# A change to a kernel

A Trainium2 kernel in raw Bass. Each change is traced through the code before it is run; then its result is given, and at the end why.

## The inputs

From the reference program:

~~~python
D_MODEL = 1024
BATCH = 1
SEQ = 256
DEPTH = 1
MLA_HEADS = 8
QK_NOPE_DIM = 64
QK_ROPE_DIM = 32
QK_HEAD_DIM = QK_NOPE_DIM + QK_ROPE_DIM
V_HEAD_DIM = 64
Q_LORA_RANK = 256
KV_LORA_RANK = 128
ROPE_THETA = 10000.0
Q_BLOCK = 128
MLA_OUT = MLA_HEADS * V_HEAD_DIM
MLA_IN = Q_LORA_RANK + KV_LORA_RANK + QK_ROPE_DIM
RWKV_HEADS = 8
RWKV_HEAD_DIM = 64
RWKV_DIM = RWKV_HEADS * RWKV_HEAD_DIM
DECAY_LORA = 64
ICLR_LORA = 64
VRES_LORA = 32
GATE_LORA = 128
RWKV_GN_EPS = 64e-5
RWKV_IN = 3 * RWKV_DIM + DECAY_LORA + ICLR_LORA + GATE_LORA
N_IN = MLA_IN + RWKV_IN
MIX_DIM = MLA_OUT + RWKV_DIM
N_EXPERTS = 32
TOP_K = 4
D_FF_EXPERT = D_MODEL
SWIGLU_LIMIT = 7.0
SWIGLU_ALPHA = 1.702
EXPERT_BLOCK = 128
DEEPNORM_ALPHA = (2 * DEPTH) ** 0.25
DEEPNORM_BETA = (8 * DEPTH) ** -0.25
LN_EPS = 1e-5
RMS_EPS = 1e-6
DEPTH_2 = 2
D_MIX = D_MODEL
HEAD_DIM = 64
FOX_WIDTH = D_MIX // 4
DIL_WIDTH = D_MIX // 4
HGRN_WIDTH = D_MIX // 2
FOX_HEADS = FOX_WIDTH // HEAD_DIM
HGRN_EXPAND = 128
def setup_inputs(seed=0):
    out = dict(first_inputs(seed))
    for name, value in second_inputs(seed + 1).items():
        if name != "x":
            out[name + "_2"] = value
    return out
def setup_inputs(seed=0):
    import zlib
    import numpy as np
    out = dict(_drawn_inputs(seed))
    spreads = {}
    factors = {'q_norm_g': 3.226,
     'kv_norm_g': 3.079,
     'mla_out_g': 2.913,
     'rwkv_w2': 4.918,
     'rwkv_a2': 3.145,
     'rwkv_k_k': 5.948,
     'rwkv_k_a': 5.257,
     'rwkv_gn_g': 4.098,
     'rwkv_gn_b': 4.517,
     'router_b': 3.451,
     'exp_b1': 7.83,
     'exp_b2': 5.177,
     'ffn1_norm_2': 4.718,
     'mix_norm_2': 4.033,
     'hgrn_lower_bounds_2': 32.443,
     'hgrn_out_norm_2': 24.764,
     'ffn2_norm_2': 5.658,
     'final_norm_2': 8.212}
    for name, (base, spread) in spreads.items():
        noise = np.random.default_rng([zlib.crc32(name.encode()), seed]).standard_normal(out[name].shape)
        drawn = base * np.exp(spread * noise) if base else spread * noise
        out[name] = jnp.asarray(drawn.astype(out[name].dtype))
    for name, factor in factors.items():
        out[name] = (out[name] * factor).astype(out[name].dtype)
    return out
~~~

## The kernel

This version passes the check below. Parts that the changes do not touch are left out, as marked.

~~~python
from contextlib import ExitStack
import numpy as np
import concourse.bass as bass
from concourse import mybir
ALU = mybir.AluOpType
ACT = mybir.ActivationFunctionType
F32 = mybir.dt.float32
F32R = mybir.dt.float32r
I32 = mybir.dt.int32
U8 = mybir.dt.uint8
AX_X = mybir.AxisListType.X
P = 128
T = 256
TT = T // P
D = 1024
DC = D // P
ALPHA = 2.0 ** 0.25
HEADS = 8
NOPE, ROPE, VDIM = 64, 32, 64
QK = NOPE + ROPE
QLORA, KVLORA = 256, 128
RW = 512
HP = RW // P
# ... lines 24 to 27 left out
E = 32
# ... lines 29 to 36 left out
RING = 12
RING2 = 4
SLOT = 2048
ADA_UNITS, IN_UNITS = 24, 8
# ... lines 41 to 44 left out
ADA_THIRD = ADA_UNITS // 3
ORDER = ([("ada0", n, n) for n in range(ADA_THIRD)] + [("in", n, (8 + n) % RING) for n in range(IN_UNITS)]
         + [("ada1", n, (n + 4) % 8) for n in range(ADA_THIRD)] + [("ada2", n, (n + 4) % 8) for n in range(ADA_THIRD)]
         + [("wo", n, slot) for n, slot in enumerate(WO_SLOTS)])
UNIT = {(kind, n): u for u, (kind, n, _) in enumerate(ORDER)}
SLOT_OF = [slot for _, _, slot in ORDER]
U_EXP = len(ORDER)
SCRATCH = 8
# ... lines 53 to 60 left out
PI_3 = float(np.float32(TWO_PI - PI_1 - PI_2))
ROUND = 1.5 * 2.0 ** 23
NEG = -1.0e30
ABSENT = -3.0e38
TAKEN = -3.3e38
H_ON_ACT = 5
X_ON_POOL = 5
def shape_constants():
    i = np.arange(P)
    f = np.float32
    base, rwkv = {}, {}
    base["ident"] = np.eye(P)
    base["ones"] = np.ones((P, P))
# ... lines 74 to 90 left out
        sel[h, h] = 1
        sel[32 + h, h] = 1
# ... lines 93 to 99 stand in the diff
    col[QK:, 0] = np.stack([-inv, inv], 1).reshape(-1)
    base["freq_mla"] = col
    inv = (np.float32(500000.0) ** (-np.arange(0, 16, 2, dtype=f) / f(16))).astype(f)
# ... lines 103 to 109 left out
    row, col = i[:, None] % CH, np.arange(CH)[None]
# ... lines 111 to 122 left out
    at, where = 0, {}
    for name, a in parts.items():
        where[name] = (at, a.shape[1])
# ... lines 126 to 128 left out
BASE_AT, BASE_N = columns(BASE_PARTS)
# ... lines 130 to 137 left out
    at, out = base, {}
# ... lines 139 to 146 left out
class Steps:
    def __init__(self, engine, sem, own):
        self.engine, self.sem, self.own, self.count = engine, sem, own, {}
    def tell(self, ins, name):
        self.count[name] = self.count.get(name, 0) + 1
        ins.then_inc(self.sem(name), 1)
    def step(self, ins, name=None):
        name = name or self.own
        self.tell(ins, name)
        self.engine.wait_ge(self.sem(name), self.count[name])
# ... lines 157 to 162 left out
        self.block = self.nc.Block()
        self.block.__enter__()
        return self
    def sem(self, name):
        return self.pool[self.names.setdefault(name, len(self.names))]
# ... lines 168 to 174 left out
def build(nc, A, out, stop=None):
    with ExitStack() as ctx:
        names = {}
        def sb(name, shape, dt=F32, where=ctx, align=32):
            names[name] = names.get(name, 0) + 1
            if names[name] > 1:
                name = f"{name}_{names[name]}"
            return where.enter_context(nc.sbuf_tensor(name, shape, dt, align_bytes=align))
        xT = sb("xT", [P, DC, T])
        hT = sb("hT", [P, DC, T])
        base = sb("base", [P, BASE_N])
# ... lines 186 to 188 left out
        ring = sb("ring", [P, RING, SLOT], where=to_experts, align=1024)
        bank = [ctx.enter_context(nc.psum_tensor(f"bank{i}", [P, 512], F32)) for i in range(8)]
# ... lines 191 to 196 left out
        used = ctx.enter_context(nc.semaphore("ring_units_used"))
# ... lines 198 to 202 left out
        ident, ones, heads64 = const("ident"), const("ones"), const("heads64")
        def par(name, c=0, n=1):
            return params[:, AT[name] + c:AT[name] + c + n]
        def slot3(k, c):
            return ring[:, k, :].rearrange("p (c n) -> p c n", c=c)
        def load_unit(sp, kind, n, src, c=None):
            u = UNIT[(kind, n)]
            if released_before(u):
                sp.wait_ge(used, released_before(u))
            slot = SLOT_OF[u]
            sp.dma_start(slot3(slot, c) if c else ring[:, slot, :], src).then_inc(loaded[slot], 16)
# ... lines 214 to 220 left out
        def sum_ada(pe, third, b, units=range(ADA_THIRD)):
            for n in units:
                unit_ready(pe, f"ada{third}", n)
                for j in range(4):
                    ins = nc.tensor.matmul(b[32 * j:32 * j + 32, :], c_wide[:, n, :], ring[:, unit_slot(f"ada{third}", n), 512 * j:512 * j + 512],
                                           start=(n == 0), stop=(n == ADA_THIRD - 1), skip_group_check=True)
                ins.then_inc(used, 1)
            return ins
# ... lines 229 to 235 left out
            return w[:, c0:c0 + n].rearrange("(c p) n -> p c n", p=P)
        block1 = ctx.enter_context(ExitStack())
# ... lines 238 to 243 stand in the diff
        mla = block1.enter_context(ExitStack())
        q_lat = sb("q_lat", [P, 2, T], where=mla)
# ... lines 246 to 248 left out
        tab = sb("tab", [P, 4, T], where=mla)
        w_uk = sb("w_uk", [P, HEADS * NOPE], where=mla)
        w_uv = sb("w_uv", [P, HEADS * VDIM], where=mla)
        own_rows, partner_rows, turn_rows = slice(NOPE, QK), slice(QK, P), slice(NOPE, P)
# ... lines 253 to 268 left out
        q_all, tmp = (ring[:, SCRATCH + 2 * j, :].rearrange("p (h t) -> p h t", t=T) for j in range(2))
        k_all = ring[0:QK, SCRATCH + 1, :].rearrange("p (h t) -> p h t", t=T)
        with ExitStack() as c1, Stage(nc, pool) as S:
# ... lines 272 to 289 left out
            roots = sb("latent_roots", [P, 2, T], where=c1)
# ... lines 291 to 379 left out
            def _(dve):
# ... lines 381 to 408 left out
                dst, bias = mod_third(0)
# ... lines 410 to 453 left out
            def _(pe):
                pe.wait_ge(sem("base_loaded"), 16)
                pe.wait_ge(sem("rows_loaded"), 16)
                nc.tensor.transpose(bank[1][:, 0:N_B], rows[0:N_B, 1, :], ident[0:N_B, 0:N_B]).then_inc(sem("params_turned"), 1)
                nc.tensor.transpose(bank[0][:, 0:N_A], rows[0:N_A, 0, :], ident[0:N_A, 0:N_A]).then_inc(sem("params_turned"), 1)
# ... lines 459 to 471 left out
                for n in range(N_TILES):
# ... lines 473 to 475 left out
                    if n == 6:
# ... lines 477 to 479 left out
                        nc.tensor.matmul(bank[6][:, T:2 * T], ones, squares[:, 2, :], start=True, stop=True).then_inc(sem("latent_sums"), 1)
                    for k, (w, h) in enumerate(parts_of([part[:, n % 3, :, :] for part in w_parts], h_parts)):
                        for c in range(DC):
# ... lines 483 to 485 left out
                            if k == 0 and c == 0 and n >= 4 and n % 2 == 0:
                                ins.then_inc(used, 1)
                    ins.then_inc(sem("tile_ready"), 1)
                pe.wait_ge(sem("tile_ready"), N_TILES)
                pe.sem_inc(used, 1)
        if stop == "inproj":
            return
# ... lines 493 to 499 stand in the diff
                    if h >= 2:
                        pe.wait_ge(sem("masked"), h - 1)
# ... lines 502 to 504 left out
                def turn(h):
                    pe.wait_ge(sem("probs_scaled"), h + 1)
                    if h >= 2:
                        pe.wait_ge(sem("turned_taken"), h - 1)
# ... lines 509 to 511 left out
                def values(h):
                    pe.wait_ge(sem("turned_taken"), h + 1)
                    if h >= 4 and h % 2 == 0:
                        pe.wait_ge(sem("out_taken"), h // 2 - 1)
                    o = bank[4 + h // 2 % 2][64 * (h % 2):64 * (h % 2) + 64, :]
                    nc.tensor.matmul(o[:, 0:T], v(h, 0), S.turned[:, h % 2, 0:T], start=True, stop=False, skip_group_check=True)
                    nc.tensor.matmul(o[:, P:T], v(h, 1), S.turned[:, h % 2, T:T + P], start=False, stop=True,
                                     skip_group_check=True).then_inc(sem("out_ready"), 1)
# ... lines 520 to 522 left out
                for h in range(n):
                    if h + 2 < n:
                        scores(h + 2)
# ... lines 526 to 531 stand in the diff
                def soften(h):
                    b = h % 2
# ... lines 534 to 536 left out
                    st.step(nc.vector.tensor_tensor(S.masked[:, b, :], bank[b][:, 0:3 * P], mask, ALU.add), "masked")
# ... lines 538 to 551 left out
                    st.tell(nc.vector.tensor_copy(dst(pair), bank[4 + pair % 2][:, 0:T]), "out_taken")
# ... lines 553 to 563 left out
            def scalar(act, st, S, after_two):
                sem = S.sem
                def exps(h):
# ... lines 567 to 570 left out
                    for a in range(TT):
                        at = slice(AT_KEYS[a], AT_KEYS[a] + KEYS[a])
                        st.tell(nc.scalar.activation(S.probs[:, b, at], S.masked[:, b, at], ACT.Exp, bias=S.shift[:, b, a:a + 1],
                                                     scale=scale, accum_out=S.den[:, b, a:a + 1]), "probs_ready")
# ... lines 575 to 586 left out
            S.masked = sb("masked", [P, 2, 3 * P], where=where)
            S.probs = sb("probs", [P, 2, 3 * P], where=where)
            S.turned = sb("turned", [P, 2, 3 * P], where=where)
            S.peak = sb("peak", [P, 2, TT], where=where)
            S.shift = sb("shift", [P, 2, TT], where=where)
            S.den = sb("den", [P, 2, TT], where=where)
# ... lines 593 to 600 stand in the diff
            PAIRS = HEADS // 2
            def heads_of(i):
                return slice(2 * i, 2 * i + 2)
# ... lines 604 to 606 left out
            def _(sp):
                sp.dma_start(lora[0:64, :], A["rwkv_w2"][0]).then_inc(recurrence_in, 16)
                sp.dma_start(lora[64:128, :], A["rwkv_a2"][0]).then_inc(recurrence_in, 16)
                sp.dma_start(g2[:, :], A["rwkv_g2"][0]).then_inc(recurrence_in, 16)
            @S.block.tensor
            def _(pe):
                def pair(i):
                    if i >= 2:
                        pe.wait_ge(sem("q_taken"), i - 1)
# ... lines 616 to 625 left out
                def other_pairs():
                    for i in range(2, PAIRS):
                        pair(i)
                    for a in range(TT):
                        nc.tensor.matmul(bank[2 + a][:, :], kv_lat[:, P * a:P * a + P], w_uv[:, :], start=True, stop=True).then_inc(sem("v_ready"), 1)
                def before_turns():
# ... lines 632 to 639 stand in the diff
                att_pe(pe, S,
# ... lines 641 to 656 stand in the diff
                def take(i):
                    act.wait_ge(sem("q_ready"), i + 1)
                    st.tell(nc.scalar.activation(q_all[:, heads_of(i), :], pairs_of(bank[6 + i % 2][:, :]), ACT.Copy), "q_taken")
                    act.wait_ge(sem("k_ready"), i + 1)
                    st.tell(nc.scalar.activation(k_all[0:NOPE, heads_of(i), :], pairs_of(bank[4 + i % 2][0:NOPE, :]), ACT.Copy), "k_taken")
# ... lines 662 to 681 stand in the diff
                def rotate(i):
                    dve.wait_ge(sem("q_taken"), i + 1)
                    own, partner, turned = (b[r, heads_of(i), :] for b, r in ((q_all, own_rows), (q_all, partner_rows), (tmp, own_rows)))
                    nc.vector.tensor_tensor(turned, partner, tab[partner_rows, 3:4, :].to_broadcast([ROPE, 2, T]), ALU.mult)
# ... lines 686 to 706 stand in the diff
        rwkv = block1.enter_context(ExitStack())
        rc = sb("rwkv_const", [P, RWKV_N], where=rwkv)
# ... lines 709 to 724 left out
        with ExitStack() as c4, Stage(nc, pool) as S:
            sem = S.sem
            sig, csum, iclr, e2, e0, e1, kk, sq = ring_scratch
# ... lines 728 to 730 left out
            def _(sp):
                sp.dma_start(rc[:, :], A["const_rwkv"]).then_inc(sem("const_loaded"), 16)
                sp.dma_start(wo_first[:, :, :], wo_rows(0)).then_inc(wo_first_loaded, 16)
                for n in range(ADA_THIRD):
                    load_ada(sp, 2, n)
            @S.block.tensor
            def _(pe):
# ... lines 738 to 741 left out
                for m in range(HP):
                    nc.tensor.matmul(bank[2 + m // 2][:, T * (m % 2):T * (m % 2) + T], lora[64:128, P * m:P * m + P], ps[64:128, 12, :],
                                     start=True, stop=True).then_inc(sem("iclr_ready"), 1)
                for m in range(HP):
# ... lines 746 to 752 stand in the diff
                    ins = nc.tensor.matmul(bank[4 + j][:, :], heads64, sq[:, 512 * j:512 * j + 512], start=True, stop=True)
                ins.then_inc(sem("bonus_ready"), 1)
# ... lines 755 to 757 left out
                for which, src, need in order:
# ... lines 759 to 769 left out
                    if which == 3:
                        pe.wait_ge(sem("mod_rows_ready"), 1)
# ... lines 772 to 777 stand in the diff
                for m in range(HP):
                    act.wait_ge(sem("decay_ready"), m // 2 * 2 + 2)
                    ins = nc.scalar.activation(sig[:, T * m:T * m + T], bank[m // 2][:, T * (m % 2):T * (m % 2) + T], ACT.Sigmoid,
                                               bias=par("rwkv_w0", m))
                st.tell(ins, "acts_done")
                for m in range(HP):
                    act.wait_ge(sem("iclr_ready"), m // 2 * 2 + 2)
                    ins = nc.scalar.activation(iclr[:, T * m:T * m + T], bank[2 + m // 2][:, T * (m % 2):T * (m % 2) + T], ACT.Sigmoid,
                                               bias=par("rwkv_a0", m))
                st.tell(ins, "acts_done")
                act.wait_ge(sem("gate_ready"), 1)
# ... lines 789 to 795 stand in the diff
                st.tell(nc.scalar.activation(e2, csum, ACT.Exp, scale=EXP_M05), "exps")
                st.tell(nc.scalar.activation(e0, e0, ACT.Exp, scale=-EXP_M05), "exps")
                for n in range(8):
                    which = (3, 0, 1, 2)[n // 2]
                    act.wait_ge(sem("nat_ready"), n + 1)
                    st.tell(nc.scalar.activation(nat[:, which, n % 2, :], bank[n % 4][:, :], ACT.Copy), "nat_taken")
# ... lines 802 to 810 stand in the diff
                st.step(nc.vector.tensor_tensor(e0, csum, sig, ALU.subtract), "csum_ready")
                dve.wait_ge(sem("acts_done"), 2)
# ... lines 813 to 830 left out
                dst, bias = mod_third(1)
# ... lines 832 to 836 left out
        with ExitStack() as c5, Stage(nc, pool) as S:
# ... lines 838 to 863 left out
            def _(sp):
                sp.wait_ge(sem("ta_ready"), 1)
                load_unit(sp, "wo", 0, wo_rows(1), 2)
                for n in range(8):
                    k = (n + 4) % 8
                    sp.wait_ge(used, UNIT[("ada2", n)] + 1)
                    sp.dma_start(ring[:, k, :], A["exp_w1"][0, 0, P * k:P * k + P, :]).then_inc(loaded[k], 16)
            @S.block.gpsimd
            def _(gps):
                gps.wait_ge(sem("low_ready"), 2)
                for n, b in enumerate(LEVELS):
                    for q in range(2):
                        if n:
                            gps.wait_ge(sem("x_ready"), 2 * (n - 1) + q + 1)
                        nc.gpsimd.tensor_tensor(low_b[:, 8 * q:8 * q + 8, :], low[:, 8 * q:8 * q + 8, :],
                                                rconst(f"lower{b}").unsqueeze(1).to_broadcast([P, 8, CH]), ALU.mult
                                                ).then_inc(sem("low_b_ready"), 1)
# ... lines 881 to 1081 left out
            def _(dve):
# ... lines 1083 to 1100 left out
                    st.step(nc.vector.tensor_tensor(inv_t[:, part, :], inv_t[:, part, :], eight("same"), ALU.add), "inv_ready")
# ... lines 1102 to 1104 left out
                    st.step(nc.vector.tensor_tensor(inv[:, part, :], inv[:, part, :], eight("same"), ALU.add), "inv_grown")
# ... lines 1106 to 1140 left out
                dst, bias = mod_third(2)
# ... lines 1142 to 1147 left out
        with ExitStack() as c6, Stage(nc, pool) as S:
            sem = S.sem
            o = hT[:, 4:8, :]
            sq = sb("sq", [P, HP, T], where=c6)
# ... lines 1152 to 1154 left out
            def _(sp):
                for n in (1, 2):
                    load_unit(sp, "wo", n, wo_rows(n + 1), 2)
# ... lines 1158 to 1179 left out
                    pe.wait_ge(sem("roots"), j + 1)
# ... lines 1181 to 1183 left out
            def _(act):
                for j in range(2):
                    act.wait_ge(sem("centered"), j + 1)
                    nc.scalar.activation(square_pairs[j], pairs[j], ACT.Square).then_inc(sem("squares"), 1)
                for j in range(2):
                    act.wait_ge(sem("vars"), j + 1)
                    nc.scalar.activation(square_pairs[j], bank[6 + j][:, :], ACT.Sqrt, bias=64e-5, scale=1.0 / 64).then_inc(sem("roots"), 1)
            @S.block.vector
            def _(dve):
                st = Steps(dve, sem, "dve_step")
                for j in range(2):
                    dve.wait_ge(sem("means"), j + 1)
                    st.tell(nc.vector.scalar_tensor_tensor(pairs[j], bank[4 + j][:, :], -1.0 / 64, pairs[j], ALU.mult, ALU.add), "centered")
                for j in range(2):
                    dve.wait_ge(sem("squares"), j + 1)
                    st.step(nc.vector.tensor_tensor(pairs[j], pairs[j], flat(gate[:, 2 * j:2 * j + 2, :]), ALU.mult))
                for j in range(2):
                    dve.wait_ge(sem("roots"), j + 1)
                    st.step(nc.vector.reciprocal(square_pairs[j], square_pairs[j]))
                    st.step(nc.vector.tensor_tensor(pairs[j], pairs[j], square_pairs[j], ALU.mult))
                    nc.vector.tensor_tensor(pairs[j], pairs[j], flat(bonus[:, 2 * j:2 * j + 2, :]), ALU.add)
# ... lines 1205 to 1208 left out
        def layer_norm(S, x, root, sq, banks, total=None):
            sem = S.sem
            mean, var = bank[banks[0]][:, 0:T], bank[banks[1]][:, 0:T]
            def tensor(pe):
                if total is not None:
                    pe.wait_ge(sem("x_added"), 1)
                    nc.tensor.matmul(mean, ones, total, start=True, stop=True).then_inc(sem("mean_ready"), 1)
# ... lines 1216 to 1225 left out
            def scalar(act):
                for j in range(4):
                    act.wait_ge(sem("centered"), j + 1)
                    nc.scalar.activation(sq[:, 2 * j:2 * j + 2, :], x[:, 2 * j:2 * j + 2, :], ACT.Square).then_inc(sem("squares"), 1)
                act.wait_ge(sem("var_ready"), 1)
                nc.scalar.activation(root, var, ACT.Sqrt, bias=1e-5, scale=1.0 / D).then_inc(sem("root_ready"), 1)
# ... lines 1232 to 1249 left out
        with ExitStack() as c7, Stage(nc, pool) as S:
            sem = S.sem
            sq = h_nat[:, :, :].rearrange("p a (c t) -> p (a c) t", t=T)
            root = sb("root", [P, T], where=c7)
# ... lines 1254 to 1257 left out
            x_gain = sb("x_gain", [P, 2, DC], where=c7)
# ... lines 1259 to 1261 left out
            work = sb("work", [P, TT, E], where=c7)
            chosen = sb("chosen", [P, TT, E], F32R, where=c7)
            chosen_f = chosen[:, :, :].bitcast(F32)
            top = sb("top", [P, TT, 8], where=c7)
            total_gate = sb("total_gate", [P, TT], where=c7)
            most = sb("most", [P, 4], where=c7)
            limits = sb("limits", [P, 3], where=c7)
            first_exp = sb("first_exp", [P, 1], where=c7)
            before_r = sb("before_r", [P, P], F32R, where=c7)
            ones_r = sb("ones_r", [P, P], F32R, where=c7)
            b = sb("b", [P, F_E + D // 2], where=c7)
            ln_pe, ln_act, ln_dve = layer_norm(S, xT, root[:, :], sq, (2, 3), total[:, :])
            @S.block.sync
            def _(sp):
                sp.wait_ge(sem("b_loaded"), 128)
                for k in range(8):
                    sp.dma_start(ring_odd[:, k, :], A["exp_w1"][0, 1, P * k:P * k + P, :]).then_inc(loaded_odd[k], 16)
                for n in (2, 3, 0, 1):
                    if 8 + n in WO_SLOTS:
                        sp.wait_ge(used, UNIT[("wo", WO_SLOTS.index(8 + n))] + 1)
                    sp.dma_start(slot3(8 + n, 2), A["exp_w2"][0, 0, T * n:T * n + T, :].rearrange("(x p) n -> p x n", p=P)
                                 ).then_inc(loaded[8 + n], 16)
            @S.block.tensor
            def _(pe):
# ... lines 1286 to 1294 left out
                pe.sem_inc(used, 2)
# ... lines 1296 to 1304 left out
                for c in range(DC):
                    if c < H_ON_ACT:
                        pe.wait_ge(sem("h_ready"), c + 1)
                    else:
                        pe.wait_ge(sem("h_ready_dve"), c - H_ON_ACT + 1)
# ... lines 1310 to 1322 left out
                nc.tensor.matmul(bank[5][:, E:2 * E], before_r[:, :], chosen[:, 1, :], start=True, stop=False)
                nc.tensor.matmul(bank[5][:, E:2 * E], ones_r[:, :], chosen[:, 0, :], start=False, stop=True)
                nc.tensor.matmul(bank[5][:, 2 * E:3 * E], ones_r[:, :], chosen[:, 0, :], start=True, stop=False)
                nc.tensor.matmul(bank[5][:, 2 * E:3 * E], ones_r[:, :], chosen[:, 1, :], start=False, stop=True).then_inc(sem("ranks_ready"), 1)
            @S.block.gpsimd
            def _(gps):
                gps.wait_ge(sem("x_gain_ready"), 1)
                for c in range(X_ON_POOL):
                    gps.wait_ge(sem("h_ready"), c + 1)
                    nc.gpsimd.tensor_scalar(xT[:, c, :], xT[:, c, :], x_gain[:, 0, c:c + 1], x_gain[:, 1, c:c + 1], ALU.mult, ALU.add)
            @S.block.scalar
            def _(act):
                act.dma_start(w_r[:, :, :], A["router_w"][0].rearrange("(c p) e -> p c e", p=P)).then_inc(sem("router_loaded"), 16)
                act.dma_start(b_r[:, :], A["router_b"].to_broadcast([P, E])).then_inc(sem("router_loaded"), 16)
# ... lines 1337 to 1341 left out
                for j in range(2):
                    nc.scalar.activation(xT[:, 4 * j:4 * j + 4, :], xT[:, 4 * j:4 * j + 4, :], ACT.Copy, scale=ALPHA).then_inc(sem("x_scaled"), 1)
                nc.scalar.activation(before_r[:, :], const("before"), ACT.Copy)
                nc.scalar.activation(ones_r[:, :], ones, ACT.Copy).then_inc(sem("rank_parts"), 1)
                act.wait_ge(sem("b_loaded"), 128)
                nc.scalar.activation(b_parts[:, :], b[:, :], ACT.Copy).then_inc(sem("b_rounded"), 1)
                ln_act(act)
                nc.scalar.activation(first_exp[:, :], ones[:, 0:1], ACT.Exp)
                act.wait_ge(sem("h_gain_ready"), 1)
                for c in range(H_ON_ACT):
                    act.wait_ge(sem("scaled"), c // 2 + 1)
                    nc.scalar.activation(hT[:, c, :], xT[:, c, :], ACT.Identity, bias=h_gain[:, 1, c:c + 1], scale=h_gain[:, 0, c:c + 1]).then_inc(sem("h_ready"), 1)
                act.wait_ge(sem("groups_ready"), 1)
                nc.scalar.activation(groups[:, :], bank[4][:, 0:T], ACT.Copy).then_inc(sem("groups_taken"), 1)
                for n in range(4):
                    if n == 3:
                        act.wait_ge(sem("shifted_logits"), 1)
                        nc.scalar.activation(work[:, :, :], work[:, :, :], ACT.Exp).then_inc(sem("exp_ready"), 1)
                    act.wait_ge(sem("h_turned"), n + 1)
                    nc.scalar.activation(h_nat[:, n // 2, 512 * (n % 2):512 * (n % 2) + 512], bank[n % 2][:, :], ACT.Copy).then_inc(sem("h_turned_taken"), 1)
                act.wait_ge(sem("x_gain_ready"), 1)
                for c in range(X_ON_POOL, DC):
                    act.wait_ge(sem("h_ready_dve"), c - H_ON_ACT + 1)
                    nc.scalar.activation(xT[:, c, :], xT[:, c, :], ACT.Identity, bias=x_gain[:, 1, c:c + 1], scale=x_gain[:, 0, c:c + 1])
            @S.block.vector
            def _(dve):
                st = Steps(dve, sem, "dve_step")
                nc.vector.tensor_tensor(h_gain[:, 0, :], par("ln1_g", 0, DC), mod[:, 32:40], ALU.mult)
                st.step(nc.vector.tensor_tensor(h_gain[:, 1, :], par("ln1_b", 0, DC), mod[:, 32:40], ALU.mult))
# ... lines 1371 to 1409 left out
                st.step(nc.vector.tensor_tensor(work[:, :, :], scores, wide(top[:, :, 0:1]), ALU.subtract), "shifted_logits")
# ... lines 1411 to 1418 left out
                dve.wait_ge(sem("exp_ready"), 1)
# ... lines 1420 to 1426 left out
        PAIRS = E // 2
        LAST = PAIRS - 1
        with ExitStack() as c8:
# ... lines 1430 to 1439 left out
            with nc.Fori(0, n_passes) as p, Stage(nc, pool) as S:
                sem = S.sem
                @S.block.sync
                def _(sp):
# ... lines 1444 to 1462 left out
                    for k in range(8):
                        sp.wait_ge(used, p * (8 * E) + (8 * E + (U_EXP - 16 + k + 1)))
                        src = A["exp_w2"][0, E - 2 + k // 4, T * (k % 4):T * (k % 4) + T, :]
                        sp.dma_start(slot3(k, 2), src.rearrange("(x p) n -> p x n", p=P)).then_inc(loaded[k], 16)
                    with sp.If(p < n_passes - 1):
                        for k in range(8):
                            sp.wait_ge(used_down, p * (4 * E) + (4 * (E - 2) + k + 1))
                            sp.dma_start(ring[:, k, :], A["exp_w1"][0, 0, P * k:P * k + P, :]).then_inc(loaded[k], 16)
# ... lines 1471 to 1473 left out
                def _(pe):
# ... lines 1475 to 1495 left out
                    def up(e, side, i):
                        if not isinstance(e, int) or e:
                            pe.wait_ge(sem("up_taken"), e)
                        pe.wait_ge(sem("chosen"), e + 1)
                        for b in range(2):
                            nc.tensor.matmul(bank[b][:, :], choose[:, side, :], b_parts[:, 512 * b:512 * b + 512],
                                             start=True, stop=False, skip_group_check=True)
                        for c in range(DC):
                            if side == 0 and c % 4 == 0:
                                pe.wait_ge(sem("xt_taken"), e + c // 4 + 1)
                            up_landed(c, side, i)
                            for q, at, b in ((0, 0, 0), (3, 64, 1), (1, 0, 1), (2, 64, 0)):
                                ins = nc.tensor.matmul(bank[b][at:at + SLOTS, :], xt[:, c, SLOTS * side:SLOTS * side + SLOTS],
                                                       (ring, ring_odd)[side][:, c, 512 * q:512 * q + 512], start=False, stop=(c == DC - 1), skip_group_check=True)
                            ins.then_inc(used, 1)
# ... lines 1511 to 1582 left out
                            nc.scalar.activation(xt[:, 4 * n:4 * n + 4, :].rearrange("p c s -> p (c s)"), bank[4 + n][:, :], ACT.Copy).then_inc(sem("xt_taken"), 1)
# ... lines 1584 to 1750 left out
        root = sb("root", [P, T])
# ... lines 1752 to 1761 left out
        masked = sb("masked", [P, 2, 3 * P])
        probs = sb("probs", [P, 2, 3 * P])
        turned = sb("turned", [P, 2, 3 * P])
# ... lines 1765 to 1774 left out
        tmp = silu[:, :, :].rearrange("p g (a t) -> p (g a) t", a=2)
# ... lines 1776 to 1827 left out
                nc.scalar.activation(root[:, :], total, ACT.Sqrt, bias=1e-6, scale=1.0 / D).then_inc(sem(f + "root"), 1)
            def turn_root(dve):
                dve.wait_ge(sem(f + "root"), 1)
# ... lines 1831 to 1845 left out
        def opening(S, f):
# ... lines 1847 to 1849 left out
            def tensor(pe):
                pe.wait_ge(sem("halves_added"), 2)
                for c in range(2):
                    ins = nc.tensor.matmul(mean, ones, halves[:, c, :], start=(c == 0), stop=(c == 1))
                ins.then_inc(sem("mean_ready"), 1)
                for c in range(4):
                    pe.wait_ge(sem("pairs_added"), c // 2 + 1)
                    ins = nc.tensor.matmul(var, ones, squares[:, 4 * (c // 2) + c % 2, :], start=(c == 0), stop=(c == 3))
                ins.then_inc(sem("var_ready"), 1)
            def scalar(act):
# ... lines 1860 to 1865 left out
                for c in range(DC):
                    act.wait_ge(sem("scaled"), c // 2 + 1)
                    nc.scalar.activation(h_parts[0][:, c, :], xT[:, c, :], ACT.Identity, bias=open_gain[:, 1, c:c + 1],
                                         scale=open_gain[:, 0, c:c + 1]).then_inc(sem(f + "h_high"), 1)
# ... lines 1870 to 1909 left out
        def ffn(S, f, L, base_unit, norm_name, first, flip, update, after, tables=None, opens=None):
# ... lines 1911 to 2072 left out
        def mixing(S, f, L, base_unit, flip, update):
# ... lines 2074 to 2086 left out
            def _(gps):
                gps.wait_ge(sem(f + "total"), 1)
                nc.gpsimd.memset(at_[:, :, :, :], 0.0).then_inc(sem(f + "cleared"), 1)
            @S.block.tensor
            def _(pe):
# ... lines 2092 to 2124 left out
                def partner(j):
# ... lines 2126 to 2134 left out
                        pe.wait_ge(sem(f + "rotated"), 2)
                    if h >= 2:
                        pe.wait_ge(sem(f + "masked"), h - 1)
# ... lines 2138 to 2148 left out
                        pe.wait_ge(sem(f + "turned_taken"), h)
# ... lines 2150 to 2152 left out
                def values(h):
                    pe.wait_ge(sem(f + "turned_taken"), h + 1)
# ... lines 2155 to 2163 left out
                    nc.tensor.matmul(o[:, P:T], v(1), turned[:, h % 2, T:T + P], start=False, stop=True,
                                     skip_group_check=True).then_inc(sem(f + "values"), 1)
# ... lines 2166 to 2257 left out
                pe.wait_ge(sem(f + "masked"), 7)
# ... lines 2259 to 2267 left out
                pe.wait_ge(sem(f + "masked"), 8)
# ... lines 2269 to 2393 left out
                def rotate(j):
                    q = qk[:, 4 + 2 * j:6 + 2 * j, :]
                    dve.wait_ge(sem(f + "partners"), j + 1)
                    st.step(nc.vector.tensor_tensor(tmp[:, 2 * j:2 * j + 2, :], pair(bk[2][:, :]), sin2, ALU.mult), f + "partner_taken")
                    st.step(nc.vector.tensor_tensor(q, q, cos2, ALU.mult))
                    st.tell(nc.vector.tensor_tensor(q, q, tmp[:, 2 * j:2 * j + 2, :], ALU.add), f + "rotated")
# ... lines 2400 to 2546 left out
                        ins = nc.vector.tensor_scalar(part_[:, :, :], const("ones")[:, 0:DC].unsqueeze(2).to_broadcast([P, DC, FOX_ROWS]), 0.0, None, ALU.mult)
# ... lines 2548 to 2589 left out
            def _(pe):
                for c in range(DC):
                    if c % 4 == 0:
                        pe.wait_ge(sem("squares"), c // 4 + 1)
                    ins = nc.tensor.matmul(bank[0][:, 0:T], ones, sq[:, c, :], start=(c == 0), stop=(c == DC - 1))
                ins.then_inc(sem("total_ready"), 1)
                for n in range(4):
                    for j in range(4):
                        c = 4 * (n // 2) + j
                        pe.wait_ge(sem("h_ready"), c + 1)
                        ins = nc.tensor.transpose(bank[1 + n][:, P * j:P * j + P], hT[:, c, P * (n % 2):P * (n % 2) + P], ident)
                    ins.then_inc(sem("y_turned"), 1)
            @S.block.scalar
            def _(act):
                for j in range(2):
                    nc.scalar.activation(sq[:, 4 * j:4 * j + 4, :], xT[:, 4 * j:4 * j + 4, :], ACT.Square).then_inc(sem("squares"), 1)
                act.wait_ge(sem("total_ready"), 1)
                nc.scalar.activation(root[:, :], bank[0][:, 0:T], ACT.Sqrt, bias=1e-6, scale=1.0 / D).then_inc(sem("root_ready"), 1)
                for n in range(4):
                    act.wait_ge(sem("y_turned"), n + 1)
                    nc.scalar.activation(y[:, n % 2, 512 * (n // 2):512 * (n // 2) + 512], bank[1 + n][:, :], ACT.Copy).then_inc(sem("y_ready"), 1)
            @S.block.vector
            def _(dve):
                st = Steps(dve, sem, "dve_step")
                dve.wait_ge(sem("root_ready"), 1)
                st.step(nc.vector.reciprocal(root[:, :], root[:, :]))
                for c in range(DC):
                    st.tell(nc.vector.scalar_tensor_tensor(hT[:, c, :], xT[:, c, :], par("final_norm_2", c), root[:, :], ALU.mult, ALU.mult), "h_ready")
            @S.block.sync
            def _(sp):
                for n in range(4):
                    sp.wait_ge(sem("y_ready"), n + 1)
                    cols = slice(512 * (n // 2), 512 * (n // 2) + 512)
                    sp.dma_start(out_rows[:, n % 2, cols], y[:, n % 2, cols]).then_inc(sem("stored"), 16)
                sp.wait_ge(sem("stored"), 64)
# ... lines 2625 to 2637 left out
    return np.concatenate([np.asarray(a, np.float32) for a in parts.values()], 1)
# ... lines 2639 to 2654 left out
~~~

## The check

Each version is built for the chip and then run in the instruction-level simulator with its race detector on. The run must end, and the outputs must be finite and agree with the reference within bounds. A version can fail by a data race, a semaphore race, a deadlock, NaN or inf, wrong values, a read of memory that it has not written, or a refusal by the build. The simulator fills memory that was never written with NaN and refuses most reads of bytes that still belong to an earlier tile. The race detector takes semaphore waits and drains, with what follows from them, as order. Queue order serves between TensorE's matmuls and transposes, except in the row-tile case below; on another engine it does not order a compute instruction's write after an earlier compute instruction's read, whatever the distance. It also counts as data races, when nothing orders them, two engines on one PSUM bank and 32-partition quadrant, reads included; two matmuls from different row tiles of one tiling mode into one bank and quadrant; and two Pool instructions in which different Q7 cores both read or both write the same 16 partitions, the cores being counted from each operand's start partition. A wait on an engine's compute instruction covers its earlier compute instructions. Most reads of SBUF or PSUM bytes last written under another tensor's name are refused, padding included.

## Change 1, to the kernel above

~~~diff
--- before.py
+++ after.py
@@ -93,7 +93,6 @@
     base["pick_head"] = sel.reshape(P, -1)
     base["before"] = (i[:, None] < i[None])
     base["slot"] = np.tile(np.arange(SLOTS), (P, 1))
-    base["rev"] = np.tile(E - np.arange(E), (P, 1))
     inv = (np.float32(10000.0) ** (-np.arange(0, ROPE, 2, dtype=f) / f(ROPE))).astype(f)
     col = np.zeros((P, 1))
     col[NOPE:QK, 0] = np.repeat(inv, 2)
@@ -238,6 +237,7 @@
         ps = sb("ps", [P, RWT, T], where=block1)
         c_wide = sb("c_wide", [P, DC, 32], where=block1)
         mod_rows = sb("mod_rows", [P, 512], where=block1)
+        out_root = sb("out_root", [P, T], where=block1)
         w_kv = sb("w_kv", [P, DC, KVLORA + NOPE], where=block1)
         w_kv_flat = w_kv[:, :, :].rearrange("p c n -> p (c n)")
         lora, g2 = w_kv_flat[:, 0:RW], w_kv_flat[:, RW:2 * RW]
@@ -493,7 +493,7 @@
         KEYS = (P, T)
         AT_KEYS = (0, P)
         def attention(n, scale):
-            def tensor(pe, S, lhs, rhs, v, queries_ready, before_turns):
+            def tensor(pe, S, lhs, rhs, v, queries_ready, before_turns, after_turn):
                 sem = S.sem
                 def scores(h):
                     queries_ready(h)
@@ -526,6 +526,7 @@
                     if h:
                         values(h - 1)
                     turn(h)
+                    after_turn(h)
                 values(n - 1)
             def vector(dve, st, S, mask, dst, after_softening):
                 sem = S.sem
@@ -593,8 +594,10 @@
         with ExitStack() as c3, Stage(nc, pool) as S:
             sem = S.sem
             sq = sb("sq", [P, 4, T], where=c3)
-            root = sb("root", [P, T], where=c3)
-            kk_raw, kk_root = ring[:, SCRATCH + 3, 0:1024], ring[:, SCRATCH + 3, 1024:2048]
+            kk_inv = sb("kk_inv", [P, T], where=c3)
+            first_rows = sb("first_rows", [P, 2], where=c3)
+            spread = sb("spread", [P, P], where=c3)
+            kk_raw, kk_squares = ring[:, SCRATCH + 3, 0:1024], ring[:, SCRATCH + 3, 1024:2048]
             v_nat = sb("v_nat", [P, TT, HEADS * VDIM], where=c3)
             attention_buffers(S, c3)
             att_pe, att_dve, att_act = attention(HEADS, float(QK ** -0.5))
@@ -632,8 +635,22 @@
                     other_pairs()
                     pe.wait_ge(sem("v_taken"), TT)
                     pe.wait_ge(sem("k_taken"), PAIRS)
+                def after_turn(h):
+                    if h == 0:
+                        pe.wait_ge(sem("q_taken"), PAIRS)
+                    elif h < ADA_THIRD:
+                        sum_ada(pe, 1, bank[6], range(h - 1, h))
+                    if h == HEADS - 2:
+                        pe.wait_ge(sem("kk_squares"), 1)
+                        for m in range(HP):
+                            ins = nc.tensor.matmul(bank[7][32 * m:32 * m + 32, 0:T], heads64[:, 0:P:4], kk_squares[:, T * m:T * m + T], start=True, stop=True,
+                                                   skip_group_check=True)
+                        ins.then_inc(sem("kk_sums"), 1)
                 def queries_ready(h):
-                    pe.wait_ge(sem("rotated"), h // 2 + 1)
+                    if h < 4:
+                        pe.wait_ge(sem("rotated"), h // 2 + 1)
+                    else:
+                        pe.wait_ge(sem("rotated_later"), h // 2 - 1)
                     pe.wait_ge(sem("k_taken"), h // 2 + 1)
                 pair(0)
                 pair(1)
@@ -641,16 +658,21 @@
                        lambda h, a: q_all[0:QK, h, P * a:P * a + P],
                        lambda h, keys: k_all[:, h, 0:keys],
                        lambda h, a: v_nat[:, a, VDIM * h:VDIM * h + VDIM],
-                       queries_ready, before_turns)
+                       queries_ready, before_turns, after_turn)
+                sum_ada(pe, 1, bank[6], range(ADA_THIRD - 1, ADA_THIRD))
                 pe.wait_ge(sem("out_squares"), 1)
-                pe.wait_ge(sem("q_taken"), PAIRS)
+                pe.wait_ge(sem("masked"), HEADS)
                 for c in range(4):
-                    ins = nc.tensor.matmul(bank[6][:, 0:T], ones, sq[:, c, :], start=(c == 0), stop=(c == 3))
+                    ins = nc.tensor.matmul(bank[0][:, 0:T], ones, sq[:, c, :], start=(c == 0), stop=(c == 3))
                 ins.then_inc(sem("sums"), 1)
-                pe.wait_ge(sem("kk_squares"), 1)
-                pe.wait_ge(sem("out_taken"), PAIRS)
-                for j in range(2):
-                    nc.tensor.matmul(bank[5 + 2 * j][:, :], heads64, kk_root[:, 512 * j:512 * j + 512], start=True, stop=True).then_inc(sem("kk_sums"), 1)
+                pe.wait_ge(sem("kk_inverted"), 1)
+                pe.wait_ge(sem("turned_taken"), HEADS)
+                for m in range(HP):
+                    r = slice(32 * m, 32 * m + 32)
+                    ins = nc.tensor.matmul(bank[2 + m // 2][:, T * (m % 2):T * (m % 2) + T], spread[r, :], kk_inv[r, :], start=True, stop=True,
+                                           tile_position=(32 * m, 0))
+                    if m % 2:
+                        ins.then_inc(sem("kk_spread"), 1)
             @S.block.scalar
             def _(act):
                 st = Steps(act, sem, "act_step")
@@ -662,20 +684,38 @@
                 def take_others():
                     for i in range(2, PAIRS):
                         take(i)
+                    for a in range(TT):
+                        act.wait_ge(sem("v_ready"), a + 1)
+                        st.tell(nc.scalar.activation(v_nat[:, a, :], bank[2 + a][:, :], ACT.Copy), "v_taken")
+                    act.wait_ge(sem("kk_made"), 1)
+                    st.tell(nc.scalar.activation(kk_squares, kk_raw, ACT.Square), "kk_squares")
                 nc.scalar.activation(ps[0:64, 12, :], ps[0:64, 12, :], ACT.Tanh)
                 nc.scalar.activation(ps[:, 13, :], ps[:, 13, :], ACT.Sigmoid)
                 for i in range(2):
                     take(i)
                 att_act(act, st, S, take_others)
+                act.wait_ge(sem("kk_sums"), 1)
+                st.tell(nc.scalar.activation(kk_inv[:, :], bank[7][:, 0:T], ACT.Sqrt), "kk_roots")
                 act.wait_ge(sem("out_taken"), PAIRS)
                 st.tell(nc.scalar.activation(sq[:, :, :], hT[:, 0:4, :], ACT.Square), "out_squares")
-                act.wait_ge(sem("kk_made"), 1)
-                st.tell(nc.scalar.activation(kk_root, kk_raw, ACT.Square), "kk_squares")
                 act.wait_ge(sem("sums"), 1)
-                st.tell(nc.scalar.activation(root[:, :], bank[6][:, 0:T], ACT.Sqrt, bias=1e-6, scale=1.0 / 512), "roots")
-                act.wait_ge(sem("kk_sums"), 2)
-                for j in range(2):
-                    nc.scalar.activation(kk_root[:, 512 * j:512 * j + 512], bank[5 + 2 * j][:, :], ACT.Sqrt)
+                st.tell(nc.scalar.activation(out_root[:, :], bank[0][:, 0:T], ACT.Sqrt, bias=1e-6, scale=1.0 / 512), "roots")
+            @S.block.gpsimd
+            def _(gps):
+                for i in range(2, PAIRS):
+                    gps.wait_ge(sem("q_taken"), i + 1)
+                    own, partner, turned = (b[r, heads_of(i), :] for b, r in ((q_all, own_rows), (q_all, partner_rows), (tmp, own_rows)))
+                    nc.gpsimd.tensor_tensor(turned, partner, tab[partner_rows, 3:4, :].to_broadcast([ROPE, 2, T]), ALU.mult).then_inc(sem("partners_turned"), 1)
+                    gps.wait_ge(sem("partners_turned"), i - 1)
+                    nc.gpsimd.tensor_tensor(own, own, tab[own_rows, 2:3, :].to_broadcast([ROPE, 2, T]), ALU.mult).then_inc(sem("turned_queries"), 1)
+                    gps.wait_ge(sem("turned_queries"), i - 1)
+                    nc.gpsimd.tensor_tensor(own, own, turned, ALU.add).then_inc(sem("rotated_later"), 1)
+                    gps.wait_ge(sem("rotated_later"), i - 1)
+                    if i == 2:
+                        for m in range(HP):
+                            ins = nc.gpsimd.tensor_scalar(kk_raw[:, T * m:T * m + T], ps[:, 4 + m, :], par("rwkv_k_k", m), None, ALU.mult)
+                        ins.then_inc(sem("kk_made"), 1)
+                        gps.wait_ge(sem("kk_made"), 1)
             @S.block.vector
             def _(dve):
                 st = Steps(dve, sem, "dve_step")
@@ -686,21 +726,22 @@
                     st.step(nc.vector.tensor_tensor(own, own, tab[own_rows, 2:3, :].to_broadcast([ROPE, 2, T]), ALU.mult))
                     st.tell(nc.vector.tensor_tensor(own, own, turned, ALU.add), "rotated")
                 def after_softening(h):
-                    if h < PAIRS:
-                        rotate(h)
                     if h == 1:
-                        for a in range(TT):
-                            dve.wait_ge(sem("v_ready"), a + 1)
-                            st.tell(nc.vector.tensor_copy(v_nat[:, a, :], bank[2 + a][:, :]), "v_taken")
+                        rotate(1)
+                for j in range(2):
+                    ins = nc.vector.tensor_reduce(first_rows[:, j:j + 1], ident[:, 16 * j:P:32], AX_X, ALU.add)
+                st.step(ins)
+                nc.vector.tensor_copy(spread[:, :].rearrange("p (j x) -> p j x", j=2), first_rows[:, :].unsqueeze(2).to_broadcast([P, 2, 64]))
                 rotate(0)
                 att_dve(dve, st, S, const("causal3"), lambda pair: hT[:, pair, :], after_softening)
-                for m in range(HP):
-                    ins = nc.vector.tensor_scalar(kk_raw[:, T * m:T * m + T], ps[:, 4 + m, :], par("rwkv_k_k", m), None, ALU.mult)
-                st.tell(ins, "kk_made")
+                dve.wait_ge(sem("kk_roots"), 1)
+                st.step(nc.vector.tensor_scalar(kk_inv[:, :], kk_inv[:, :], 1e-12, None, ALU.max))
+                st.tell(nc.vector.reciprocal(kk_inv[:, :], kk_inv[:, :]), "kk_inverted")
                 dve.wait_ge(sem("roots"), 1)
-                st.step(nc.vector.reciprocal(root[:, :], root[:, :]))
-                for c in range(4):
-                    nc.vector.scalar_tensor_tensor(hT[:, c, :], hT[:, c, :], par("mla_out_g", c), root[:, :], ALU.mult, ALU.mult)
+                nc.vector.reciprocal(out_root[:, :], out_root[:, :])
+                for j in range(2):
+                    dve.wait_ge(sem("kk_spread"), j + 1)
+                    nc.vector.tensor_tensor(kk_raw[:, 512 * j:512 * j + 512], kk_raw[:, 512 * j:512 * j + 512], bank[2 + j][:, :], ALU.mult)
         if stop == "mla":
             return
         mla.close()
@@ -746,7 +787,6 @@
                     ins = nc.tensor.matmul(bank[4 + m // 2][:, T * (m % 2):T * (m % 2) + T], g2[:, P * m:P * m + P], ps[:, 13, :],
                                            start=True, stop=True)
                 ins.then_inc(sem("gate_ready"), 1)
-                sum_ada(pe, 1, bank[6])
                 pe.wait_ge(sem("rk_ready"), 1)
                 pe.wait_ge(sem("gate_taken"), 1)
                 for j in range(2):
@@ -772,6 +812,12 @@
                         for k in range(4):
                             ins = nc.tensor.transpose(bank[7][:, P * k:P * k + P], mod_rows[:, P * k:P * k + P], ident)
                         ins.then_inc(sem("mod_turned"), 1)
+            @S.block.gpsimd
+            def _(gps):
+                nc.gpsimd.tensor_tensor(hT[:, 0:4, :], hT[:, 0:4, :], out_root[:, :].unsqueeze(1).to_broadcast([P, 4, T]), ALU.mult).then_inc(sem("out_normed"), 1)
+                gps.wait_ge(sem("out_normed"), 1)
+                for c in range(4):
+                    nc.gpsimd.tensor_scalar(hT[:, c, :], hT[:, c, :], par("mla_out_g", c), None, ALU.mult)
             @S.block.scalar
             def _(act):
                 st = Steps(act, sem, "act_step")
@@ -789,7 +835,6 @@
                 for j in range(2):
                     ins = nc.scalar.activation(flat(gate[:, 2 * j:2 * j + 2, :]), bank[4 + j][:, :], ACT.Copy)
                 st.tell(ins, "gate_taken")
-                act.wait_ge(used, UNIT[("ada1", ADA_THIRD - 1)] + 1)
                 st.tell(nc.scalar.activation(mod_rows[:, :], bank[6][:, :], ACT.Copy), "mod_rows_ready")
                 act.wait_ge(sem("csum_ready"), 2)
                 st.tell(nc.scalar.activation(e1, csum, ACT.Exp, scale=-EXP_M05), "exps")
@@ -802,9 +847,6 @@
             @S.block.vector
             def _(dve):
                 st = Steps(dve, sem, "dve_step")
-                st.step(nc.vector.tensor_scalar(sq, sq, 1e-12, None, ALU.max))
-                st.step(nc.vector.reciprocal(sq, sq))
-                st.step(nc.vector.tensor_tensor(kk, kk, sq, ALU.mult))
                 dve.wait_ge(sem("const_loaded"), 16)
                 dve.wait_ge(sem("acts_done"), 1)
                 st.step(nc.vector.tensor_tensor_scan(csum, rconst("no_start"), sig, 0.0, ALU.mult, ALU.add), "csum_ready")
~~~

### Trace

1. Hunks, in order.
- H1 drops the constant `rev` from `base`.
- H2 adds `out_root` [128,256] fp32 in `block1`.
- H3/H4 add the hook `after_turn(h)` behind `turn(h)` on TensorE.
- H5 (stage c3) drops `root`, adds `kk_inv` [128,256], `first_rows` [128,2] and `spread` [128,128], and renames `kk_root` to `kk_squares` (ring slot 11, columns 1024:2048).
- H6 defines `after_turn`: `sum_ada` third 1 into `bank[6]`, four column-tile matmuls into `bank[7]`, `kk_sums`. `queries_ready` splits into `rotated` and `rotated_later`.
- H7 moves the output sums to `bank[0]` and adds four matmuls with `tile_position=(32 * m, 0)` into `bank[2]` and `bank[3]`, with `kk_spread`.
- H8 (ScalarE) takes over the `v_nat` copies, squares `kk_raw` earlier, takes Sqrt into `kk_inv` and `out_root`. A new GpSimd block rotates pairs 2 and 3 and makes `kk_raw`.
- H9 (VectorE) rotates only pairs 0 and 1, builds `spread`, inverts `kk_inv`, multiplies `kk_raw` by `bank[2 + j]`.
- H10 and H12 (stage c4) remove `sum_ada(pe, 1, bank[6])` and ScalarE's wait on `used`.
- H11 adds a GpSimd block in c4 that scales `hT[:, 0:4, :]`.
- H13 removes three VectorE steps on `sq` and `kk`.

2. H1. No printed line uses `rev`; the lines that read constants by name are partly left out.

3. Space. Growth per partition: `out_root` 1024 B; in c3, `kk_inv` 1024 + `spread` 512 + `first_rows` 8 − `root` 1024 = 520 B. Small; no total can be formed.

4. `bank[6]` and `sum_ada`. The loop calls `after_turn(h)` for h = 0..7, and ADA_THIRD = 24 // 3 = 8. h=0 waits `q_taken` ≥ 4, so all `take(i)` reads of `bank[6 + i % 2]` have ended. h=1 runs unit 0 with start=True, h=4 unit 3, h=7 unit 6; the call after `att_pe` runs unit 7 with stop=True. Eight units, eight increments of `used`. Does anything else write `bank[6]` inside the group? `pair(2)` and `pair(3)` are issued by `other_pairs`, called in `before_turns`; its call site is left out, but `sum_ada`'s first unit follows it by the printed wait `q_taken` ≥ 4 at h=0, needing all pairs. The output sums left `bank[6]` for `bank[0]`. The four column tiles j write different quadrants, each with its own first matmul. The `load_ada(sp, 1, n)` lines are left out.

5. Removed wait `act.wait_ge(used, ...)` in c4. The writer of `bank[6]` now lies in stage c3, the reader `mod_rows` copy in c4. The stage's exit code is left out, but ScalarE's printed wait on `gate_ready`, which a later TensorE matmul of c4 raises, stands before that copy and covers the earlier matmuls into `bank[6]`.

6. `bank[7]` at h = 6. `heads64[:, 0:P:4]` is [128,32]; output partitions 32m:32m+32, 256 columns. These are column tiles on distinct quadrants, all reading partitions 0:128, so one row tile. Last reader of `bank[7]` is `take(3)`, covered by `q_taken` ≥ 4 at h=0. The operand waits `kk_squares` ≥ 1. ScalarE's Sqrt waits `kk_sums` ≥ 1, put on m=3, which covers m=0..2. All 128 partitions of columns 0:256 are written before `kk_inv` is filled.

7. Cycle test on `kk_squares`. ScalarE in `take_others` waits `kk_made`; GpSimd gives it at i=2 after `q_taken` ≥ 3, which `take(2)` issued earlier in the same `take_others`. GpSimd needs nothing later from ScalarE for i=2. For i=3 it needs `q_taken` ≥ 4, also earlier. `rotated_later` counts: h=4,5 need 1, h=6,7 need 2; GpSimd gives 1 and 2. `rotated` needs 1 for h=0,1 and 2 for h=2,3; `rotate(0)` and `rotate(1)` give both. Counts agree, no cycle.

8. `spread`. `ident[:, 16j:P:32]` summed gives `first_rows[p, j]` = 1 where p % 32 = 16j. `st.step(ins)` orders the copy after both reduces. `spread[p, 64j + x]` = `first_rows[p, j]`. In `bank[7]`, row 32m + c holds the sum for the head of channel 4c: c=0 is head half 0, c=16 is channel 64, half 1. So output partitions 0:64 get row 32m and 64:128 row 32m+16: the arithmetic is right. The copy carries no increment, but TensorE's wait on `kk_inverted`, a later VectorE instruction, covers it.

9. The spread matmuls, by hand. Operands `spread[r, :]` [32,128] and `kk_inv[r, :]` [32,256] start at partition 32m, matching `tile_position=(32 * m, 0)`.
- m=0: row tile 0, `bank[2][:, 0:256]`, partitions 0:128.
- m=1: row tile 32, `bank[2][:, 256:512]`, partitions 0:128.
- m=2: row tile 64, `bank[3][:, 0:256]`.
- m=3: row tile 96, `bank[3][:, 256:512]`.
Earlier readers of these banks: the `v_nat` copies are covered by `v_taken` ≥ 2; `turned_taken` ≥ 8 covers the takes of turned probabilities, whose banks are in left-out lines.
Is m=1 ordered after m=0? The only waits, `kk_inverted` and `turned_taken`, stand before the loop. Inside it, `if m % 2: ins.then_inc(sem("kk_spread"), 1)` increments after m=1 and m=3; TensorE waits on nothing. All four have the same shape, K=32 and M=128, so one tiling mode. The Trainium skill, "PSUM — Partial Sum Buffer", states that different row tiles may not access one bank at the same time, that software must synchronise them, and that disjoint columns of a bank and quadrant still collide. The check excludes queue order across row tiles. So m=0 and m=1 are two row tiles writing all four quadrants of `bank[2]` unordered, and m=2, m=3 do the same in `bank[3]`. This is a bank conflict on every schedule.

10. GpSimd block in c3. `turned` is `tmp[64:96]`, `partner` is `q_all[96:128]`, both inputs of the first instruction start at 96, the second's at 64. Every operand spans 32 partitions, counted from its own start. Could different cores touch one 16-partition group unordered? Each instruction is followed by a wait on its own semaphore: values i − 1 = 1, then 2. The four `tensor_scalar` calls read and write partitions 0:128 with the same core mapping and end in `kk_made`. All operands are SBUF. VectorE's rotation touches heads 0:4, GpSimd's heads 4:8. The waits close it.

11. `bank[0]` sums. `soften` reads `bank[h % 2]`; `masked` ≥ 8 covers all reads. ScalarE's read waits `sums`; VectorE's reciprocal waits `roots`. Ordered.

12. Final `kk_raw` multiply. It writes bytes that ScalarE's Square read; chain `kk_squares` → `kk_sums` → `kk_roots` reaches VectorE first. j=0 waits `kk_spread` ≥ 1 and reads `bank[2]` while TensorE writes `bank[3]`: different banks. One PSUM input only.

13. Stage c4. GpSimd's second group waits `out_normed`. `out_root` lives in `block1`, written under that name in c3. H13's removed steps held only VectorE's own waits; the scan still waits `const_loaded` and `acts_done`. `kk_raw` in c3 already holds the normalised value; the mapping of `kk` in `ring_scratch` is left out.

14. Weighing. Steps 4, 6, 7, 8 and 10 to 12 close on printed waits; steps 2, 5 and 13 touch left-out lines. The one fault certain on every schedule is step 9: row tiles 0 and 32 into `bank[2]` with no wait between them, met near the end of stage c3. The forecast is a data race there.

Verdict before the run: it fails with a data race (chance of passing: 7 in 100).

### Result

The version failed with a data race.

~~~text
PsumBankConflict: PSUM bank conflict (core 0): PE WRITE(bank2) and the earlier PE WRITE(bank2) both use PSUM bank 2, partitions 0-31, and nothing orders them: the earlier instruction is PE instruction #612 and engine PE is only synchronized with PE instructions through #603. PSUM collision: two Tensor Engine matmuls from different row tiles (stationary operands at SBUF partitions 0 and 32, tiling mode 32x128) write the same PSUM bank quadrant (partitions 0-127 and 0-127) without ordering. The PE array runs different row tiles of one tiling mode concurrently; on trn2 this is NRT error 1004 (PSUM_COLLISION) at 4 or more fp32 columns per matmul and silently wrong sums at 1-2 columns.
Prior Instruction I-1215 :  PE Matmult wait:S[stage11]>=8 out=[dt.float32@bank2_set:[[512, 128], [1, 256]]] in=[dt.float32@kk_inv_set:[[256, 32], [1, 256]], dt.float32@spread_set:[[128, 32], [1, 128]]] start_tensor_calc=True stop_tensor_calc=True tile_size=(32, 128) tile_position=(0, 0) 
Current Instruction I-1216 :  PE Matmult out=[dt.float32@bank2_set+256:[[512, 128], [1, 256]]] in=[dt.float32@kk_inv_set+8192:[[256, 32], [1, 256]], dt.float32@spread_set+4096:[[128, 32], [1, 128]]] start_tensor_calc=True stop_tensor_calc=True tile_size=(32, 128) tile_position=(32, 0)  update:S[stage20]++1
~~~

## Trying a fix

Step 9 found it: PE #612 and the next matmul, at `tile_position` (0, 0) and (32, 0) in mode 32x128, write `bank2` unordered; m=2 and m=3 repeat it in `bank[3]`. A completion wait before each later matmul supplies the order and keeps both banks' layout.

~~~diff
--- before.py
+++ after.py
@@ -669,9 +669,10 @@
                 pe.wait_ge(sem("turned_taken"), HEADS)
                 for m in range(HP):
+                    if m:
+                        pe.wait_ge(sem("kk_spread"), m)
                     r = slice(32 * m, 32 * m + 32)
                     ins = nc.tensor.matmul(bank[2 + m // 2][:, T * (m % 2):T * (m % 2) + T], spread[r, :], kk_inv[r, :], start=True, stop=True,
                                            tile_position=(32 * m, 0))
-                    if m % 2:
-                        ins.then_inc(sem("kk_spread"), 1)
+                    ins.then_inc(sem("kk_spread"), 1)
             @S.block.scalar
             def _(act):
@@ -741,5 +742,5 @@
                 nc.vector.reciprocal(out_root[:, :], out_root[:, :])
                 for j in range(2):
-                    dve.wait_ge(sem("kk_spread"), j + 1)
+                    dve.wait_ge(sem("kk_spread"), 2 * j + 2)
                     nc.vector.tensor_tensor(kk_raw[:, 512 * j:512 * j + 512], kk_raw[:, 512 * j:512 * j + 512], bank[2 + j][:, :], ALU.mult)
         if stop == "mla":
~~~

Each spread matmul now starts after its predecessor has completed, so both bank pairs are ordered. `kk_spread` rises to 4; VectorE waits for 2 and 4, matching banks 2 and 3. Every increment follows the earlier ones through a wait, so no semaphore race or cycle arises, and no memory is added. The remaining risk is a fault hidden behind this one, in the left-out loads of third 1 or in stage c4's use of `hT`; a pass is the likelier outcome. Chance of passing: 84 in 100.

The patched version passed the check.

The pass confirms the diagnosis and the patch cures the fault: each spread matmul waits for its predecessor's completion. It gives up the overlap of the four row tiles, m=1 with m=2 included, whose banks differ. Separate banks for the row tiles would leave them free to overlap. The patched version was not run on a chip, and no hunk was tested alone.

## Why change 1 failed

The rule comes from the Trainium skill, "PSUM — Partial Sum Buffer": different row tiles may not use one bank at the same time, and software must order them. At 4 or more fp32 columns the collision is error 1004; these matmuls write 256 columns, so a chip would raise it too. Before the change, the matmuls on `kk_root` took all 128 rows of `heads64` and wrote `bank[5]` and `bank[7]`, so they had one row tile and queue order served.

The trace in hindsight. Step 9 decided it and holds, with the pair, the bank and the tiling mode. Step 14 overstates: it counts step 4 among those that close on printed waits, while step 4 itself names left-out lines. The second pair, m=2 and m=3 in `bank[3]`, was not reached by the failing run; the patched version orders it as well. Steps 2, 4, 5 and 13 rested on left-out lines (uses of `rev`, the call of `before_turns`, the ada1 loads, the stage exit, `ring_scratch`), and step 9 left the banks of `turn` open. The patched version keeps the code of those steps and passes, so the check found no fault in them.

To carry over. When a change adds matmuls whose `tile_position` rows differ, list the output bank and quadrants of each: two matmuls from different row tiles of one tiling mode that write one bank and quadrant need a wait or an explicit drain between them, or outputs in separate banks or quadrants, since disjoint columns and TensorE queue order do not separate them.
